# A change to a kernel

A Trainium2 kernel in raw Bass. Each change is traced through the code before it is run; then its result is given, and at the end why.

## The inputs

From the reference program:

~~~python
D_MODEL = 1024
BATCH = 1
SEQ = 1024
DEPTH = 1
HEAD_DIM = 64
N_DIFF_HEADS = 4
DIFF_V_DIM = 2 * HEAD_DIM
N_FOX_HEADS = 8
DIFF_WIDTH = N_DIFF_HEADS * DIFF_V_DIM
FOX_WIDTH = N_FOX_HEADS * HEAD_DIM
MIX_WIDTH = DIFF_WIDTH + FOX_WIDTH
ROT_DIM = HEAD_DIM // 4
ROPE_THETA = 500000.0
Q_BLOCK = 128
DQ_W = N_DIFF_HEADS * 2 * HEAD_DIM
DK_W = N_DIFF_HEADS * 2 * HEAD_DIM
DV_W = DIFF_WIDTH
FQ_W = FOX_WIDTH
FK_W = FOX_WIDTH
FV_W = FOX_WIDTH
FF_W = N_FOX_HEADS
IN_WIDTH = DQ_W + DK_W + DV_W + FQ_W + FK_W + FV_W + FF_W
IN_SPLITS = [DQ_W, DQ_W + DK_W, DQ_W + DK_W + DV_W, DQ_W + DK_W + DV_W + FQ_W,
             DQ_W + DK_W + DV_W + FQ_W + FK_W, DQ_W + DK_W + DV_W + FQ_W + FK_W + FV_W]
N_EXPERTS = 32
TOP_K = 4
D_EXPERT = D_MODEL
SWIGLU_ALPHA = 1.702
SWIGLU_LIMIT = 7.0
MOE_BLOCK = 128
PLE_DIM = 256
NORM_EPS = 1e-5
kernel_name = "hymba_style_diff_fox_moe_block"
_drawn_inputs = setup_inputs
def setup_inputs(seed: int = 0) -> dict:
    key = jax.random.key(seed)
    ks = jax.random.split(key, 24)
    nrm = jax.random.normal
    L, D, E, I = DEPTH, D_MODEL, N_EXPERTS, D_EXPERT
    return {
        "x": nrm(ks[0], (BATCH, SEQ, D), jnp.float32),
        "p": nrm(ks[1], (L, BATCH, SEQ, PLE_DIM), jnp.float32),
        "positions": (jnp.arange(SEQ, dtype=jnp.int32)[None, :]
                      + jax.random.randint(ks[2], (BATCH, 1), 0, 4096, dtype=jnp.int32)),
        "g_attn": 1.0 + 0.02 * nrm(ks[3], (L, D), jnp.float32),
        "w_in": nrm(ks[4], (L, D, IN_WIDTH), jnp.float32) * D ** -0.5,
        "lambda_q1": 0.1 * nrm(ks[5], (L, HEAD_DIM), jnp.float32),
        "lambda_k1": 0.1 * nrm(ks[6], (L, HEAD_DIM), jnp.float32),
        "lambda_q2": 0.1 * nrm(ks[7], (L, HEAD_DIM), jnp.float32),
        "lambda_k2": 0.1 * nrm(ks[8], (L, HEAD_DIM), jnp.float32),
        "g_subln": 1.0 + 0.02 * nrm(ks[9], (L, DIFF_V_DIM), jnp.float32),
        "b_forget": 2.0 + 0.5 * nrm(ks[10], (L, N_FOX_HEADS), jnp.float32),
        "w_out": nrm(ks[11], (L, MIX_WIDTH, D), jnp.float32) * MIX_WIDTH ** -0.5,
        "g_moe": 1.0 + 0.02 * nrm(ks[12], (L, D), jnp.float32),
        "w_router": nrm(ks[13], (L, D, E), jnp.float32) * D ** -0.5,
        "b_router": 0.01 * nrm(ks[14], (L, E), jnp.float32),
        "w_e1": nrm(ks[15], (L, E, D, 2 * I), jnp.float32) * D ** -0.5,
        "b_e1": 0.01 * nrm(ks[16], (L, E, 2 * I), jnp.float32),
        "w_e2": nrm(ks[17], (L, E, I, D), jnp.float32) * I ** -0.5,
        "b_e2": 0.01 * nrm(ks[18], (L, E, D), jnp.float32),
        "g_ple": 1.0 + 0.02 * nrm(ks[19], (L, D), jnp.float32),
        "w_ple_gate": nrm(ks[20], (L, D, D), jnp.float32) * D ** -0.5,
        "w_ple_proj": nrm(ks[21], (L, PLE_DIM, D), jnp.float32) * PLE_DIM ** -0.5,
        "g_final": 1.0 + 0.02 * nrm(ks[22], (D,), jnp.float32),
    }
def setup_inputs(seed=0):
    import zlib
    import numpy as np
    out = dict(_drawn_inputs(seed))
    spreads = {}
    factors = {'lambda_q1': 32.06, 'b_e1': 8.0, 'b_e2': 8.0, 'g_ple': 45.312, 'g_final': 7.969}
    for name, (base, spread) in spreads.items():
        noise = np.random.default_rng([zlib.crc32(name.encode()), seed]).standard_normal(out[name].shape)
        drawn = base * np.exp(spread * noise) if base else spread * noise
        out[name] = __import__('jax').numpy.asarray(drawn.astype(out[name].dtype))
    for name, factor in factors.items():
        out[name] = (out[name] * factor).astype(out[name].dtype)
    return out
~~~

## The kernel

This version passes the check below. Parts that the changes do not touch are left out, as marked.

~~~python
from contextlib import ExitStack
import numpy as np
import concourse.bass as bass
from concourse import mybir
F32 = mybir.dt.float32
F32R = mybir.dt.float32r
I32 = mybir.dt.int32
U32 = mybir.dt.uint32
ALU = mybir.AluOpType
ACT = mybir.ActivationFunctionType
AX = mybir.AxisListType
ds = bass.ds
P = 128
D = 1024
T = 1024
KD = D // P
NT = T // P
# ... lines 18 to 25 left out
E_ = 32
TOPK = 4
# ... lines 28 to 32 left out
NPASS = (T * TOPK + E_ * (BR - 1)) // BR + 1
DQ0, DK0, DV0 = 0, 512, 1024
FQ0, FK0, FV0, FF0 = 1536, 2048, 2560, 3072
TWO_PI_1 = 6.28125
TWO_PI_2 = float(np.float32(2 * np.pi - 6.28125) // np.float32(2.0 ** -21) * 2.0 ** -21)
TWO_PI_3 = 2 * np.pi - 6.28125 - TWO_PI_2
PI_BELOW = 3.1415925
ROUND = 1.5 * 2.0 ** 23
class Steps:
    def __init__(self, eng, sem, start=0):
        self.eng, self.sem, self.start, self.n = eng, sem, start, 0
    def step(self, ins):
        self.n += 1
        ins.then_inc(self.sem, 1)
        self.eng.wait_ge(self.sem, self.start + self.n)
def settle(eng, sem):
    eng.sem_inc(sem("settled"), 1)
def phase_prepare(nc, dram, g, sem):
    with ExitStack() as ctx:
        def sb(name, shape, dt=F32):
            return ctx.enter_context(nc.sbuf_tensor(name, shape, dt))
        def ps(name, shape, dt=F32):
            return ctx.enter_context(nc.psum_tensor(name, shape, dt))
        x_in = [sb(f"x_in{j}", [P, D]) for j in range(2)]
        x_scaled = [sb(f"x_scaled{j}", [P, D]) for j in range(2)]
        squares = [sb(f"squares{j}", [P, D]) for j in range(2)]
        ssq = sb("ssq", [P, 2])
        rstd = sb("rstd", [P, 2])
# ... lines 61 to 69 stand in the diff
        lam_e = sb("lam_e", [P, 2])
        w_f = sb("w_f", [P, KD, N_FOX])
        b_f = sb("b_f", [N_FOX, 1])
        z = sb("z", [N_FOX, T])
        z_e = sb("z_e", [N_FOX, T])
        z_l = sb("z_l", [N_FOX, T])
        ones8 = sb("ones8", [N_FOX, T])
        turned = [ps(f"turned{j}", [P, KD, P]) for j in range(2)]
        z_ps = ps("z_ps", [N_FOX, T])
        xT, ident = g["xT"], g["ident"]
        block = ctx.enter_context(nc.Block())
        @block.sync
# ... lines 82 to 93 stand in the diff
                sp.dma_start(lam_in[:, n, :], dram[name][0].partition_broadcast(P)).then_inc(sem("a_lam"), 16)
            sp.dma_start(g["mask"][:, :], dram["c_mask"]).then_inc(sem("a_mask"), 16)
            sp.dma_start(g["rot"][:, :], dram["c_rot"]).then_inc(sem("a_rot"), 16)
            sp.dma_start(g["gain"][:, 0:1], dram["g_subln"]).then_inc(sem("a_gain"), 16)
            sp.wait_ge(sem("a_negc"), 1)
            sp.dma_start(dram["negc"], z_e[:, :]).then_inc(sem("a_out"), 16)
            sp.wait_ge(sem("a_out"), 16)
            sp.wait_ge(sem("a_mask"), 16)
            sp.wait_ge(sem("a_rot"), 16)
        @block.scalar
        def _(act):
            with act.Fori(0, NT // 2) as i:
                for j in range(2):
# ... lines 107 to 122 stand in the diff
            pool.wait_ge(sem("a_half"), 1)
            with pool.Fori(0, NT // 2) as i:
                for j in range(2):
                    pool.wait_ge(sem("a_mean"), 2 * i + j + 1)
                    nc.gpsimd.tensor_tensor(rstd[:, j:j + 1], rstd[:, j:j + 1], g["minus_half"][:, 0:1], ALU.pow).then_inc(sem("a_rstd"), 1)
        @block.tensor
        def _(pe):
            pe.wait_ge(sem("a_ident"), 16)
            with pe.Fori(0, NT // 2) as i:
                for j in range(2):
                    pe.wait_ge(sem("a_xs"), 2 * i + j + 1)
                    pe.wait_ge(sem("a_turned_free"), 2 * i + j + 1)
                    for k in range(KD):
                        ins = nc.tensor.transpose(turned[j][:, k, :], x_scaled[j][:, k * P:(k + 1) * P], ident[:, :])
                    ins.then_inc(sem("a_turned"), 1)
            pe.wait_ge(sem("a_turned_free"), NT + 2)
            pe.wait_ge(sem("a_wf"), 16)
            for h in range(2):
                for k in range(KD):
                    ins = nc.tensor.matmul(z_ps[:, h * 512:(h + 1) * 512], w_f[:, k, :],
                                           xT[:, k, h * 512:(h + 1) * 512], start=k == 0, stop=k == KD - 1)
            ins.then_inc(sem("a_zps"), 1)
        @block.vector
        def _(dve):
# ... lines 147 to 154 stand in the diff
                    dve.wait_ge(sem("a_rstd"), 2 * i + j + 1)
                    nc.vector.tensor_scalar(x_scaled[j][:, :], x_in[j][:, :], rstd[:, j:j + 1], None,
                                            ALU.mult).then_inc(sem("a_xs"), 1)
                    dve.wait_ge(sem("a_xs"), 2 * i + j + 1)
                    dve.sem_inc(sem("a_x_free"), 1)
                for j in range(2):
                    dve.wait_ge(sem("a_turned"), 2 * i + j + 1)
# ... lines 162 to 167 stand in the diff
            own.step(nc.vector.memset(ones8[:, :], 1.0))
            nc.vector.tensor_scalar(z[:, :], z_ps[:, :], b_f[:, 0:1], None, ALU.add).then_inc(sem("a_z"), 1)
            dve.wait_ge(sem("a_z"), 1)
            nc.vector.scalar_tensor_tensor(z_l[:, :], z[:, :], -1.0, z[:, :], ALU.mult, ALU.min).then_inc(sem("a_z"), 1)
            dve.wait_ge(sem("a_ze"), 1)
            nc.vector.tensor_scalar(z_e[:, :], z_e[:, :], 1.0, None, ALU.add).then_inc(sem("a_z"), 1)
            dve.wait_ge(sem("a_zl"), 1)
            own.step(nc.vector.tensor_scalar(z[:, :], z[:, :], 0.0, None, ALU.min))
            own.step(nc.vector.tensor_tensor(z_l[:, :], z_l[:, :], z[:, :], ALU.subtract))
            nc.vector.tensor_tensor_scan(z_e[:, :], ones8[:, :], z_l[:, :], 0.0, ALU.mult, ALU.add).then_inc(sem("a_negc"), 1)
            dve.wait_ge(sem("a_lam"), 64)
            for n in range(2):
                nc.vector.tensor_tensor_reduce(lam_junk[:, :], lam_in[:, 2 * n, :], lam_in[:, 2 * n + 1, :], 1.0, 0.0,
                                               ALU.mult, ALU.add, lam_s[:, n:n + 1]).then_inc(sem("a_lams"), 1)
                dve.wait_ge(sem("a_lams"), n + 1)
            dve.wait_ge(sem("a_lame"), 1)
            own.step(nc.vector.tensor_tensor(g["neg_lam"][:, :], lam_e[:, 1:2], lam_e[:, 0:1], ALU.subtract))
# ... lines 185 to 205 stand in the diff
    NH = 4
    with ExitStack() as ctx:
        def sb(name, shape, dt=F32):
            return ctx.enter_context(nc.sbuf_tensor(f"{tag}_{name}", shape, dt))
        def ps(name, shape, dt=F32):
            return ctx.enter_context(nc.psum_tensor(f"{tag}_{name}", shape, dt))
        def s(name):
            return sem(f"{tag}_{name}")
        w_qkv = [sb(f"w_qkv{j}", [P, 3, KD, P]) for j in range(2)]
        q_raw = sb("q_raw", [P, T])
        k_raw = sb("k_raw", [P, T])
        qT = sb("qT", [P, T]) if diff else q_raw
        kT = sb("kT", [P, T]) if diff else k_raw
        v = sb("v", [P, NT, P])
        prob = [[sb(f"prob{b}{m}", [P, T]) for m in range(2)] for b in range(2)]
# ... lines 221 to 227 left out
        if not diff:
            negc = [sb(f"negc{m}", [P, T]) for m in range(2)]
            negc_d = [sb(f"negc_d{m}", [P, NT, P]) for m in range(2)]
        score = [ps(f"score{m}", [P, T]) for m in range(2)]
# ... lines 232 to 237 left out
        wr = dram["w_in"][0].rearrange("(k p) n -> p k n", p=P)
        block = ctx.enter_context(nc.Block())
        @block.sync
        def _(sp):
            with sp.Fori(0, NH // 2) as i:
                for j in range(2):
                    sp.wait_ge(s("w_free"), 2 * i + j + 1)
                    for n, c0 in enumerate((q0, k0, v0)):
                        sp.dma_start(w_qkv[j][:, n, :, :], wr[:, :, ds((2 * i + j) * P + c0, P)]).then_inc(s(f"w{j}"), 16)
                    if diff:
                        share = NPASS * BR // NH
                        sp.wait_ge(s("zeros"), 1)
                        sp.dma_start(dram["y"][ds((2 * i + j) * share, share), :].rearrange("(n p) d -> p n d", p=P),
                                     zeros[:, :].unsqueeze(1).broadcast_to([P, share // P, D])).then_inc(s("cleared"), 16)
                    if not diff:
                        sp.wait_ge(s("negc_free"), 2 * i + j + 1)
                        for m in range(2):
                            sp.dma_start(negc[m][:, :], dram["negc"][ds((2 * i + j) * 2 + m, 1), :].broadcast_to([P, T])
# ... lines 256 to 259 left out
        def _(pe):
            pe.sem_inc(s("w_free"), 2)
            with pe.Fori(0, NH // 2) as i:
                for j in range(2):
# ... lines 264 to 272 left out
                    if diff:
                        for n, raw in enumerate((q_raw, k_raw)):
# ... lines 275 to 350 left out
        def _(act):
# ... lines 352 to 354 left out
            with act.Fori(0, NH // 2) as i:
                for j in range(2):
# ... lines 357 to 391 left out
                    out = mixT[:, ds(n_head + (0 if diff else N_DIFF), 1), :].rearrange("p a t -> p (a t)")
# ... lines 393 to 395 left out
        def _(pool):
            if diff:
                nc.gpsimd.memset(zeros[:, :], 0.0).then_inc(s("zeros"), 1)
                with pool.Fori(0, NH // 2) as i:
                    for j in range(2):
                        n_head = 2 * i + j
                        for n, (raw, to) in enumerate(((q_raw, qT), (k_raw, kT))):
                            pool.wait_ge(s("raw"), per_raw * n_head + n + 1)
                            nc.gpsimd.tensor_tensor(to[:, :], raw[:, :], g["cos"][:, :], ALU.mult).then_inc(s("cos"), 1)
                        pool.wait_ge(s("mean"), n_head + 1)
                        nc.gpsimd.tensor_tensor(o_ss[:, :], o_ss[:, :], g["minus_half"][:, :], ALU.pow).then_inc(s("rstd"), 1)
            else:
                pool.sem_inc(s("negc_free"), 1)
                with pool.Fori(0, NH // 2) as i:
                    for j in range(2):
                        n_head = 2 * i + j
                        for m in range(2):
                            pool.wait_ge(s("negc"), 32 * n_head + 32)
                            nc.gpsimd.tensor_tensor(negc_d[m][:, :, :], negc[m][:, :].rearrange("p (a t) -> p a t", t=P),
                                                    g["mask"][:, T - P:T].unsqueeze(1).broadcast_to([P, NT, P]),
                                                    ALU.add).then_inc(s("negc_d"), 1)
        @block.vector
        def _(dve):
# ... lines 419 to 421 left out
            with dve.Fori(0, NH // 2) as i:
                own = Steps(dve, s("dve"), i * per)
                for j in range(2):
                    n_head = 2 * i + j
                    if diff:
                        for n, to in enumerate((qT, kT)):
                            dve.wait_ge(s("rotated"), 2 * n_head + n + 1)
                            own.step(nc.vector.tensor_tensor(prob[0][n][:, :], score[n][:, :], g["sin"][:, :], ALU.mult))
                            dve.wait_ge(s("cos"), 2 * n_head + n + 1)
                            nc.vector.tensor_tensor(to[:, :], to[:, :], prob[0][n][:, :], ALU.add).then_inc(s("roped"), 1)
# ... lines 432 to 456 left out
                    for step in range(NT + 2):
                        if diff and 1 <= step <= NT:
                            normalise(step - 1)
                        if step < NT:
                            width = (step + 1) * P
                            for m in range(2):
# ... lines 463 to 468 left out
                                if diff:
                                    own.step(nc.vector.tensor_tensor_reduce(
                                        p[:, 0:width], score[m][:, 0:width], g["mask"][:, T - width:T], 1.0, 3 * NEG,
# ... lines 472 to 498 left out
                assert own.n == per, own.n
DVE_STEPS_DIFF = 2 * (2 + 3 * NT + 2 * NT + NT + 2)
DVE_STEPS_FOX = 2 * (2 * NT + 2 * (NT - 1) + 3 * NT)
def phase_route(nc, dram, g, sem):
    with ExitStack() as ctx:
        def sb(name, shape, dt=F32):
            return ctx.enter_context(nc.sbuf_tensor(f"c_{name}", shape, dt))
        def ps(name, shape, dt=F32):
            return ctx.enter_context(nc.psum_tensor(f"c_{name}", shape, dt))
        def s(name):
            return sem(f"c_{name}")
        w_out = sb("w_out", [P, KD, D])
        w_r = sb("w_r", [P, KD, E_])
        b_r = sb("b_r", [P, E_])
        g_moe = sb("g_moe", [P, D])
        before = sb("before", [P, P])
        ones = sb("ones", [P, P])
        tokens = sb("tokens", [P, NT], I32)
        zeros = sb("zeros", [P, E_ * T // P], I32)
# ... lines 518 to 526 left out
        squares = [sb(f"squares{j}", [P, D]) for j in range(2)]
        ssq = sb("ssq", [P, 2])
        rstd = sb("rstd", [P, 2])
        logits = sb("logits", [P, E_])
        top = sb("top", [P, 8])
        top_i = sb("top_i", [P, 8], U32)
        top_f = sb("top_f", [P, 8])
        neg_top = sb("neg_top", [P, 1])
        gsum = sb("gsum", [P, 1])
        onehot = sb("onehot", [P, NT, TOPK, E_])
        chosen = sb("chosen", [P, E_])
        chosen_sum = sb("chosen_sum", [P, E_])
        place = sb("place", [P, NT, TOPK])
        place_e = sb("place_e", [P, TOPK, E_])
# ... lines 541 to 547 stand in the diff
        pass_start = sb("pass_start", [P, E_])
        counts = sb("counts", [P, E_])
        ones32 = sb("ones32", [P, E_])
        big = sb("big", [P, NT * TOPK, E_])
        in_pass = sb("in_pass", [1, NPASS, E_])
        in_tmp = sb("in_tmp", [1, NPASS, E_])
        tab = sb("tab", [1, 3, NPASS])
        tab_t = sb("tab_t", [1, NPASS])
        acc = [ps(f"acc{j}", [P, D]) for j in range(2)]
        turned = ps("turned", [P, KD, P])
        rt_ps = ps("rt_ps", [P, E_])
# ... lines 559 to 565 stand in the diff
            for k in range(0, KD, 2):
                sp.dma_start(w_out[:, k:k + 2, :], wr[:, k:k + 2, :]).then_inc(s("w_out"), 16)
            sp.dma_start(w_r[:, :, :], dram["w_router"][0].rearrange("(k p) n -> p k n", p=P)).then_inc(s("w_r"), 16)
            sp.dma_start(b_r[:, :], dram["b_router"][0].partition_broadcast(P)).then_inc(s("w_r"), 16)
            sp.dma_start(g_moe[:, :], dram["g_moe"][0].partition_broadcast(P)).then_inc(s("w_r"), 16)
            sp.dma_start(before[:, :], dram["c_before"]).then_inc(s("w_r"), 16)
            sp.dma_start(tokens[:, :], dram["c_tokens"]).then_inc(s("tokens"), 16)
            sp.wait_ge(s("zeros"), 1)
            sp.dma_start(dram["lists"].rearrange("(p n) a -> p (n a)", p=P), zeros[:, :]).then_inc(s("cleared"), 16)
            with sp.Fori(0, NT // 2) as i:
                for j in range(2):
                    sp.wait_ge(s("x_free"), 2 * i + j + 1)
                    sp.dma_start(x_in[j][:, :], dram["x"][0, ds((2 * i + j) * P, P), :]).then_inc(s(f"x{j}"), 16)
            sp.wait_ge(s("cleared"), 16)
        def pipeline(eng, step):
            step(0, 0)
            with eng.Fori(0, NT // 2 - 1) as i:
                for c in (1, 2):
# ... lines 584 to 586 left out
        def _(pool):
# ... lines 588 to 590 left out
            nc.gpsimd.memset(ones[:, :], 1.0).then_inc(s("ones"), 1)
# ... lines 592 to 598 left out
            def scatter(t):
                pool.wait_ge(s("lists"), t + 1)
                for k in range(TOPK):
# ... lines 602 to 604 left out
            put_stage(0)
            put_stage(1)
            root(0)
            pool.wait_ge(s("cleared"), 16)
            pool.wait_ge(s("tokens"), 16)
            for t in range(NT):
                if t + 2 < NT:
                    put_stage(t + 2)
                if t + 1 < NT:
                    root(t + 1)
                if t:
                    scatter(t - 1)
            scatter(NT - 1)
            pool.wait_ge(s("scattered"), 16 * NT * TOPK)
# ... lines 619 to 633 stand in the diff
            def count(t):
                pe.wait_ge(s("chosen"), t + 1)
                nc.tensor.matmul(pl_ps[:, :], before[:, :], chosen[:, :], start=True, stop=False)
                nc.tensor.matmul(pl_ps[:, :], ones[:, :], chosen_sum[:, :], start=False, stop=True).then_inc(s("place"), 1)
            def step(i, c):
                t, j = 2 * i + c, c % 2
                if c < NT - 1:
                    project(i, c + 1)
                pe.wait_ge(s("hn"), t + 1)
                pe.wait_ge(s("hT"), t + 1)
                for k in range(KD):
                    ins = nc.tensor.transpose(turned[:, k, :], hn[j][:, k * P:(k + 1) * P], ident[:, :])
                ins.then_inc(s("turned"), 1)
                pe.wait_ge(s("turned"), t + 1)
                if c < NT - 1:
                    pe.sem_inc(s("stage_free"), 1)
                if c:
                    count(t - 1)
                pe.wait_ge(s("hT"), t + 2)
                for k in range(KD):
                    ins = nc.tensor.matmul(rt_ps[:, :], hT[j][:, k, :], w_r[:, k, :], start=k == 0, stop=k == KD - 1)
                ins.then_inc(s("logits"), 1)
# ... lines 656 to 661 stand in the diff
            nc.tensor.matmul(pl_ps[:, :], ones[:, :], chosen_sum[:, :], start=True, stop=True).then_inc(s("place"), 1)
        @block.scalar
        def _(act):
            for j in range(2):
                act.sem_inc(s(f"h1_out{j}"), 16)
                act.sem_inc(s(f"hn_out{j}"), 16)
            def squares_of(i, c):
                t, j = 2 * i + c, c % 2
                act.wait_ge(s("h1"), t + 1)
                nc.scalar.activation(squares[j][:, :], h1[j][:, :], ACT.Square, accum_out=ssq[:, j:j + 1]).then_inc(s("ssq"), 1)
                act.dma_start(dram["h1"][ds(t * P, P), :], h1[j][:, :]).then_inc(s(f"h1_out{j}"), 16)
            def store(i, c):
                t, j = 2 * i + c, c % 2
                act.wait_ge(s("hn"), t + 1)
                act.dma_start(dram["hn"][ds(t * P, P), :], hn[j][:, :]).then_inc(s(f"hn_out{j}"), 16)
            def step(i, c):
                t = 2 * i + c
                if c < NT - 1:
                    squares_of(i, c + 1)
                act.wait_ge(s("neg_top"), t + 1)
                nc.scalar.activation(gates[:, ds(t * TOPK, TOPK)], top[:, 0:TOPK], ACT.Exp, bias=neg_top[:, 0:1],
                                     accum_out=gsum[:, 0:1]).then_inc(s("gates"), 1)
                if c < NT - 1:
                    store(i, c + 1)
# ... lines 686 to 692 left out
        def _(dve):
# ... lines 694 to 700 left out
            dve.wait_ge(s("w_r"), 64)
# ... lines 702 to 717 left out
            def choose(i, c):
                t = 2 * i + c
                own = Steps(dve, s("choose"), t * (4 + TOPK + 4))
# ... lines 721 to 728 left out
                for k in range(TOPK):
                    own.step(nc.vector.tensor_scalar(onehot[:, ds(t, 1), k, :].rearrange("p a e -> p (a e)"), experts[:, :],
                                                     top_f[:, k:k + 1], None, ALU.is_equal))
                oh = onehot[:, ds(t, 1), :, :].rearrange("p a k e -> p (a k) e")
# ... lines 733 to 735 left out
                gt = gates[:, ds(t * TOPK, TOPK)]
                own.step(nc.vector.reciprocal(gsum[:, :], gsum[:, :]))
                own.step(nc.vector.tensor_scalar(gt, gt, gsum[:, 0:1], None, ALU.mult))
                own.step(nc.vector.tensor_tensor(place_e[:, :, :], oh, gt.unsqueeze(2).broadcast_to([P, TOPK, E_]), ALU.mult))
                settle(dve, s)
                own.step(nc.vector.tensor_reduce(dense[:, ds(t, 1), :].rearrange("p a e -> p (a e)"),
                                                 place_e[:, :, :].rearrange("p k e -> p e k"), AX.X, ALU.add))
                assert own.n == 4 + TOPK + 4, own.n
            def put(i, c):
                t = 2 * i + c
                own = Steps(dve, s("put"), t * 6)
                oh = onehot[:, ds(t, 1), :, :].rearrange("p a k e -> p (a k) e")
                place_t = place[:, ds(t, 1), :].rearrange("p a k -> p (a k)")
                dve.wait_ge(s("place"), t + 1)
                own.step(nc.vector.tensor_copy(n_tmp[:, :], pl_ps[:, :]))
                own.step(nc.vector.tensor_tensor(place_e[:, :, :], oh, n_tmp[:, :].unsqueeze(1).broadcast_to([P, TOPK, E_]), ALU.mult))
# ... lines 752 to 754 left out
                own.step(nc.vector.scalar_tensor_tensor(row[:, :], top_f[:, 0:TOPK], float(T), place_t, ALU.mult, ALU.add))
                own.step(nc.vector.tensor_copy(lists_i[:, ds(t, 1), :].rearrange("p a k -> p (a k)"), row[:, :]))
                dve.sem_inc(s("lists"), 1)
            def step(i, c):
                t, j = 2 * i + c, c % 2
                dve.wait_ge(s("turned"), t + 1)
                nc.vector.tensor_copy(hT[j][:, :, :], turned[:, :, :]).then_inc(s("hT"), 1)
                if c:
                    put(i, c - 1)
                if c < NT - 1:
                    add(i, c + 1)
                choose(i, c)
                if c < NT - 1:
                    norm(i, c + 1)
# ... lines 769 to 773 left out
            own = Steps(dve, s("dve"))
# ... lines 775 to 778 left out
            for b in range(1, T // BR):
                own.step(nc.vector.tensor_scalar(n_tmp[:, :], counts[:, :], float(b * BR), None, ALU.is_gt))
                own.step(nc.vector.tensor_tensor(n_pass[:, :], n_pass[:, :], n_tmp[:, :], ALU.add))
            own.step(nc.vector.tensor_tensor_scan(pass_end[:, :], ones32[:, :], n_pass[:, :], 0.0, ALU.mult, ALU.add))
            own.step(nc.vector.tensor_tensor(pass_start[:, :], pass_end[:, :], n_pass[:, :], ALU.subtract))
            own.step(nc.vector.tensor_tensor(big[:, :, :], onehot[:, :, :, :].rearrange("p t k e -> p (t k) e"),
                                             pass_start[:, :].unsqueeze(1).broadcast_to([P, NT * TOPK, E_]), ALU.mult))
            own.step(nc.vector.tensor_reduce(first[:, :, :].rearrange("p t k -> p (t k)"), big[:, :, :], AX.X, ALU.add))
            own.step(nc.vector.scalar_tensor_tensor(first[:, :, :], first[:, :, :], float(BR), place[:, :, :], ALU.mult, ALU.add))
# ... lines 788 to 793 left out
            own.step(nc.vector.tensor_tensor(in_pass[:, :, :], in_pass[:, :, :], in_tmp[:, :, :], ALU.subtract))
            for n, values in enumerate((experts, pass_start, counts)):
                own.step(nc.vector.tensor_tensor(in_tmp[:, :, :], in_pass[:, :, :], over(values), ALU.mult))
                own.step(nc.vector.tensor_reduce(tab[:, n, :], in_tmp[:, :, :], AX.X, ALU.add))
            own.step(nc.vector.tensor_tensor(tab_t[:, :], passes[0:1, :], tab[:, 1, :], ALU.subtract))
            own.step(nc.vector.tensor_scalar(tab_t[:, :], tab_t[:, :], float(BR), None, ALU.mult))
            own.step(nc.vector.tensor_tensor(tab[:, 2, :], tab[:, 2, :], tab_t[:, :], ALU.subtract))
            own.step(nc.vector.tensor_scalar(tab[:, 2, :], tab[:, 2, :], 0.0, None, ALU.max))
            own.step(nc.vector.scalar_tensor_tensor(tab[:, 1, :], tab[:, 0, :], float(T), tab_t[:, :], ALU.mult, ALU.add))
            own.step(nc.vector.tensor_scalar(tab[:, 1, :], tab[:, 1, :], float(E_ * T - BR), None, ALU.min))
            own.step(nc.vector.tensor_copy(g["table"][:, 0:3 * NPASS], tab[:, :, :].rearrange("p a n -> p (a n)")))
            own.step(nc.vector.tensor_copy(g["table"][:, 3 * NPASS:], pass_end[0:1, E_ - 1:E_]))
def phase_experts(nc, dram, g, sem):
    with ExitStack() as ctx:
        def sb(name, shape, dt=F32):
            return ctx.enter_context(nc.sbuf_tensor(f"e_{name}", shape, dt))
        def ps(name, shape, dt=F32):
            return ctx.enter_context(nc.psum_tensor(f"e_{name}", shape, dt))
        def s(name):
            return sem(f"e_{name}")
# ... lines 814 to 846 left out
        def expert(eng, p):
            return eng.value_load(table[0:1, ds(p, 1)], min_val=0, max_val=E_ - 1)
        def first_row(eng, p):
            return eng.value_load(table[0:1, ds(p + NPASS, 1)], min_val=0, max_val=E_ * T - BR)
        def rows_left(eng, p):
            return eng.value_load(table[0:1, ds(p + 2 * NPASS, 1)], min_val=0, max_val=T)
# ... lines 853 to 857 left out
        def low(eng, vec, who, p, c):
            eng.wait_ge(s("hi"), C * p + c + 1)
            slot, cols = c % (AHEAD + 1), share[who]
            vec.tensor_tensor(lo[slot][:, :, cols], raw[c % RAW][:, :, cols], hi[slot][:, :, cols].bitcast(F32),
                              ALU.subtract).then_inc(s(f"lo_{who}"), 1)
        @block.sync
        def _(sp):
# ... lines 865 to 868 left out
            with sp.Fori(0, NPASS - 1) as p:
                with sp.If(rows_left(sp, p) > 0):
                    e = expert(sp, p)
                    for c in range(C):
# ... lines 873 to 877 left out
                        sp.dma_start(raw[c % RAW][:, :, :],
                                     src[:, ds(e, 1), half * KH:(half + 1) * KH, n * W:(n + 1) * W].rearrange("p e k n -> p (e k) n")
                                     ).then_inc(s(f"w{c}"), 16)
        @block.gpsimd
        def _(pool):
            pool.sem_inc(s("lo_pool"), C)
            def fetch_numbers(start):
                for b in range(PB):
                    pool.dma_start(rows_i[b][:, :], dram["lists"][ds(start + b * P, P), :]).then_inc(s(f"rows{b}"), 16)
# ... lines 887 to 913 left out
        def _(pe):
# ... lines 915 to 930 left out
            def up(p, c, blocks):
# ... lines 932 to 940 left out
                for b in range(blocks):
                    if half == 0:
                        nc.tensor.matmul(prod[j % 2][:, b, :], sel[:, :], b1[:, j * W:(j + 1) * W], start=True, stop=False)
                    for k in range(KH):
                        for i, (x, w) in enumerate(((xT_hi, w_hi), (xT_hi, w_lo), (xT_lo, w_hi))):
# ... lines 946 to 948 left out
            def down(p, n, blocks):
# ... lines 950 to 957 left out
                for b in range(blocks):
                    for k in range(KH):
                        for i, (a, w) in enumerate(((act_hi, w_hi), (act_hi, w_lo), (act_lo, w_hi))):
# ... lines 961 to 990 left out
        def _(act):
# ... lines 992 to 1007 left out
            with act.Fori(0, NPASS - 1) as p:
                rows = rows_left(act, p)
                y_rows = dram["y"][ds(p * BR, BR), :].rearrange("(b q) d -> q b d", q=P)
# ... lines 1011 to 1061 left out
        def _(dve):
# ... lines 1063 to 1071 left out
            nc.vector.tensor_tensor(b1[E_:2 * E_, :], y[E_:2 * E_, :], b1[E_:2 * E_, :].bitcast(F32), ALU.subtract
                                    ).then_inc(s("b1_split"), 1)
            def select(p):
                e = expert(dve, p)
                for part in range(2):
                    nc.vector.tensor_copy(sel[part * E_:(part + 1) * E_, :],
                                          ident[part * E_:(part + 1) * E_, ds(e + part * E_, 1)].broadcast_to([E_, P])
                                          ).then_inc(s("sel"), 1)
            def low_x(n, b):
                cols = slice(b * P, (b + 1) * P)
                dve.wait_ge(s("xT_hi"), PB * n + b + 1)
                nc.vector.tensor_tensor(xT_lo[:, :, cols], turned[:, :, :], xT_hi[:, :, cols].bitcast(F32),
                                        ALU.subtract).then_inc(s("xT"), 1)
# ... lines 1085 to 1091 left out
            with dve.Fori(0, NPASS - 1) as p:
# ... lines 1093 to 1108 left out
                def low_act(blocks, j):
                    dve.wait_ge(s("act_hi"), G1 * p + j + 1)
                    tiles = slice(FT * j, FT * (j + 1))
                    nc.vector.tensor_tensor(act_lo[:, tiles, 0:blocks, :], act_ps[j % 2][:, :, 0:blocks, :],
                                            act_hi[:, tiles, 0:blocks, :].bitcast(F32), ALU.subtract).then_inc(s("act"), 1)
# ... lines 1114 to 1141 left out
def phase_finish(nc, dram, g, sem, out):
    with ExitStack() as ctx:
        def sb(name, shape, dt=F32):
            return ctx.enter_context(nc.sbuf_tensor(f"z_{name}", shape, dt))
        def ps(name, shape, dt=F32):
            return ctx.enter_context(nc.psum_tensor(f"z_{name}", shape, dt))
        def s(name):
            return sem(f"z_{name}")
        KP = PLE // P
        w_gate = sb("w_gate", [P, KD, D])
# ... lines 1152 to 1155 left out
        y_rows = [sb(f"y_rows{j}", [P, TOPK, D]) for j in range(2)]
# ... lines 1157 to 1181 left out
        def _(sp):
            sp.dma_start(b2[:, :], dram["b_e2"][0]).then_inc(s("b2"), 16)
            def load(i, c):
                t, n, j = 2 * i + c, i + c // 2, c % 2
                sp.wait_ge(s("h1_free"), t + 1)
                sp.dma_start(h1[j][:, :], dram["h1"][ds(t * P, P), :]).then_inc(s(f"h1{j}"), 16)
                sp.wait_ge(s("p_free"), t + 1)
                sp.dma_start(p_in[j][:, :], dram["p"][0, 0, ds(t * P, P), :]).then_inc(s(f"p{j}"), 16)
# ... lines 1190 to 1192 left out
            sp.dma_start(w_gate[:, :, :], dram["w_ple_gate"][0].rearrange("(k p) n -> p k n", p=P)).then_inc(s("w_gate"), 16)
            sp.dma_start(g_final[:, :], dram["g_final"].partition_broadcast(P)).then_inc(s("g_final"), 16)
# ... lines 1195 to 1199 left out
        def _(pool):
            def gather(t):
                if t >= 2:
                    pool.wait_ge(s("h2"), t - 1)
                for k in range(TOPK):
                    nc.gpsimd.indirect_dma_start(out=y_rows[t % 2][:, k, :], out_offset=None, in_=dram["y"],
                                                 in_offset=bass.IndirectOffsetOnAxis(
                                                     ap=g["y_row"][:, t * TOPK + k:t * TOPK + k + 1], axis=0)
# ... lines 1208 to 1231 left out
        def _(pe):
# ... lines 1233 to 1245 left out
            def step(i, c):
                t, n_j, j = 2 * i + c, i + c // 2, c % 2
                if c < NT - 1:
                    turn_dense(i, c + 1)
                pe.wait_ge(s("hn"), t + 1)
                pe.wait_ge(s("hT"), t + 1)
                for k in range(KD):
                    ins = nc.tensor.transpose(turned[:, k, :], hn[j][:, k * P:(k + 1) * P], ident[:, :])
                ins.then_inc(s("h_turned"), 1)
                if c < NT - 1:
                    biases(i, c + 1)
                pe.wait_ge(s(f"p{j}"), 16 * n_j + 16)
                pe.wait_ge(s("proj_free"), t + 1)
                for k in range(KP):
                    ins = nc.tensor.transpose(proj_ps[:, k * P:(k + 1) * P], p_in[j][:, k * P:(k + 1) * P], ident[:, :])
                ins.then_inc(s("p_free"), 1)
                pe.wait_ge(s("pT"), t + 1)
                for n in range(2):
# ... lines 1264 to 1269 stand in the diff
                    for k in range(KD):
                        ins = nc.tensor.matmul(gate_ps[:, n * 512:(n + 1) * 512], hT[j][:, k, :],
                                               w_gate[:, k, n * 512:(n + 1) * 512], start=k == 0, stop=k == KD - 1)
                ins.then_inc(s("gate"), 1)
            pe.wait_ge(s("b2"), 16)
# ... lines 1275 to 1281 stand in the diff
            act.sem_inc(s("sig"), 1)
            def turn_dense(i, c):
                t, j = 2 * i + c, c % 2
                act.wait_ge(s("dense_turned"), t + 1)
                nc.scalar.activation(denseT[j][:, :], bias_ps[0:E_, 0:P], ACT.Copy).then_inc(s("denseT"), 1)
            def turn_p(i, c):
                t, j = 2 * i + c, c % 2
                act.wait_ge(s("p_free"), t + 3)
                nc.scalar.activation(pT[j][:, :, :], proj_ps[:, 0:PLE].rearrange("p (k t) -> p k t", t=P), ACT.Copy
                                     ).then_inc(s("pT"), 1)
            def sum_squares(i, c, of, ready):
                t, j = 2 * i + c, c % 2
                act.wait_ge(s(ready), t + 1)
                nc.scalar.activation(squares[j][:, :], h[j][:, :], ACT.Square, accum_out=stat[j][:, of:of + 1]
# ... lines 1296 to 1300 left out
            def store(i, c):
                t, j = 2 * i + c, c % 2
                act.wait_ge(s("final"), t + 1)
                act.dma_start(out[0, ds(t * P, P), :], result[j][:, :]).then_inc(s(f"out{j}"), 16)
            def step(i, c):
                if c:
                    sigmoid(i, c - 1)
                if c < NT - 1:
                    turn_dense(i, c + 1)
                turn_p(i, c)
                if c:
                    sum_squares(i, c - 1, 1, "h3")
                    store(i, c - 1)
                if c < NT - 1:
                    sum_squares(i, c + 1, 0, "h2")
# ... lines 1316 to 1326 left out
        def _(dve):
# ... lines 1328 to 1331 left out
            def combine(i, c):
                t, n_j, j = 2 * i + c, i + c // 2, c % 2
                own = Steps(dve, s("h2_steps"), t * TOPK)
# ... lines 1335 to 1339 left out
                dve.wait_ge(s(f"y{j}"), 16 * TOPK * n_j + 16 * TOPK)
                for k in range(TOPK):
                    ins = nc.vector.scalar_tensor_tensor(h[j][:, :], y_rows[j][:, k, :], gates[:, ds(t * TOPK + k, 1)],
                                                         h[j][:, :], ALU.mult, ALU.add)
                    if k < TOPK - 1:
# ... lines 1345 to 1368 left out
            def step(i, c):
                turn(i, c)
                if c:
                    finish(i, c - 1)
                if c < NT - 1:
                    combine(i, c + 1)
# ... lines 1375 to 1379 left out
def constants():
    k = np.arange(P)
    ident = np.eye(P, dtype=np.float32)
    mask = np.zeros((P, T), np.float32)
    mask[:, T - P:][k[None, :] > k[:, None]] = NEG
    inv = np.zeros((P, 1), np.float32)
    rot = np.zeros((P, P), np.float32)
    half = ROT // 2
    for h in range(0, P, HD):
        for n in range(half):
            f = np.float32(500000.0) ** np.float32(-2.0 * n / ROT)
# ... lines 1391 to 1393 left out
    before = (k[:, None] < k[None, :]).astype(np.float32)
    tokens = (np.arange(NT)[None, :] * P + k[:, None]).astype(np.int32)
    return {"c_ident": ident, "c_mask": mask, "c_inv_freq": inv, "c_rot": rot, "c_before": before,
            "c_tokens": tokens}
def build(nc, dram, out):
    for name, shape, dt in (("negc", (N_FOX, T), F32), ("h1", (T, D), F32), ("hn", (T, D), F32),
                            ("lists", (E_ * T, 1), I32), ("y", (NPASS * BR, D), F32)):
        dram[name] = nc.dram_tensor(f"scratch_{name}", shape, dt, kind="Internal").ap()
    with ExitStack() as ctx:
        sems = {}
        def sem(name):
            if name not in sems:
                sems[name] = nc.alloc_semaphore(name=name)
            return sems[name]
# ... lines 1408 to 1411 left out
        def sb(name, shape, dt=F32):
            return ctx.enter_context(nc.sbuf_tensor(name, shape, dt))
        g = {"ident": sb("ident", [P, P]), "minus_half": sb("minus_half", [P, NT]), "gates": sb("gates", [P, NT * TOPK]),
             "dense": sb("dense", [P, NT, E_]), "y_row": sb("y_row", [P, NT * TOPK], I32),
             "table": sb("table", [1, 3 * NPASS + 1], I32)}
        with nc.sbuf_tensor("mixT", [P, KD, T], F32) as mixT:
            g["mixT"] = mixT
            with ExitStack() as inner:
                for name, shape in (("xT", [P, KD, T]), ("mask", [P, T]), ("rot", [P, P]), ("gain", [P, 1]),
                                    ("neg_lam", [P, 1]), ("sin", [P, T]), ("cos", [P, T])):
# ... lines 1422 to 1433 left out
_INS = ["x", "p", "positions", "g_attn", "w_in", "lambda_q1", "lambda_k1", "lambda_q2", "lambda_k2",
        "g_subln", "b_forget", "w_out", "g_moe", "w_router", "b_router", "w_e1", "b_e1", "w_e2", "b_e2",
        "g_ple", "w_ple_gate", "w_ple_proj", "g_final"]
def kernel(**inputs):
# ... lines 1438 to 1442 left out
    arrays, dram = {}, {}
    given = {name: _np.ascontiguousarray(inputs[name]) for name in _INS}
    for name in ("g_attn", "g_ple"):
        given[name] = _np.ascontiguousarray(given[name].reshape(KD, P).T)
    for name in ("b_forget", "g_subln"):
        given[name] = _np.ascontiguousarray(given[name].T)
    given.update(constants())
    for name, a in given.items():
        arrays[f"in_{name}_dram"] = a
        dram[name] = nc.dram_tensor(f"in_{name}_dram", a.shape, _mybir.dt.from_np(a.dtype), kind="ExternalInput").ap()
    out = nc.dram_tensor("out_0_dram", (1, T, D), _mybir.dt.float32, kind="ExternalOutput").ap()
# ... lines 1454 to 1456 left out
~~~

## The check

Each version is built for the chip and then run in the instruction-level simulator with its race detector on. The run must end, and the outputs must be finite and agree with the reference within bounds. A version can fail by a data race, a semaphore race, a deadlock, NaN or inf, wrong values, a read of memory that it has not written, or a refusal by the build. The simulator fills memory that was never written with NaN and refuses most reads of bytes that still belong to an earlier tile.

## Change 1, to the kernel above

~~~diff
--- before.py
+++ after.py
@@ -61,9 +61,9 @@
         g_attn = sb("g_attn", [P, KD])
         pos_i = sb("pos_i", [P, T], I32)
         inv_freq = sb("inv_freq", [P, 1])
-        ang = sb("ang", [P, T])
-        turns = sb("turns", [P, T])
-        reduced = sb("reduced", [P, T])
+        ang = sb("ang", [P, P])
+        turns = sb("turns", [P, P])
+        reduced = [sb(f"reduced{n}", [P, T]) for n in range(2)]
         lam_in = sb("lam_in", [P, 4, HD])
         lam_junk = sb("lam_junk", [P, HD])
         lam_s = sb("lam_s", [P, 2])
@@ -82,12 +82,12 @@
         def _(sp):
             sp.dma_start(ident[:, :], dram["c_ident"]).then_inc(sem("a_ident"), 16)
             sp.dma_start(g_attn[:, :], dram["g_attn"]).then_inc(sem("a_g"), 16)
+            sp.dma_start(pos_i[:, :], dram["positions"][0].partition_broadcast(P)).then_inc(sem("a_pos"), 16)
+            sp.dma_start(inv_freq[:, :], dram["c_inv_freq"]).then_inc(sem("a_inv"), 16)
             with sp.Fori(0, NT // 2) as i:
                 for j in range(2):
                     sp.wait_ge(sem("a_x_free"), 2 * i + j + 1)
                     sp.dma_start(x_in[j][:, :], dram["x"][0, ds((2 * i + j) * P, P), :]).then_inc(sem(f"a_x{j}"), 16)
-            sp.dma_start(pos_i[:, :], dram["positions"][0].partition_broadcast(P)).then_inc(sem("a_pos"), 16)
-            sp.dma_start(inv_freq[:, :], dram["c_inv_freq"]).then_inc(sem("a_inv"), 16)
             sp.dma_start(w_f[:, :, :], dram["w_in"][0].rearrange("(k p) n -> p k n", p=P)[:, :, FF0:FF0 + N_FOX]).then_inc(sem("a_wf"), 16)
             sp.dma_start(b_f[:, :], dram["b_forget"]).then_inc(sem("a_bf"), 16)
             for n, name in enumerate(("lambda_q1", "lambda_k1", "lambda_q2", "lambda_k2")):
@@ -107,16 +107,15 @@
                     act.wait_ge(sem(f"a_x{j}"), 16 * i + 16)
                     nc.scalar.activation(squares[j][:, :], x_in[j][:, :], ACT.Square,
                                          accum_out=ssq[:, j:j + 1]).then_inc(sem("a_ssq"), 1)
+            act.wait_ge(sem("a_red"), 1)
+            for to, red in zip((g["sin"], g["cos"]), reduced):
+                nc.scalar.activation(to[:, :], red[:, :], ACT.Sin).then_inc(sem("a_sin"), 1)
             act.wait_ge(sem("a_z"), 2)
             nc.scalar.activation(z_e[:, :], z_l[:, :], ACT.Exp).then_inc(sem("a_ze"), 1)
             act.wait_ge(sem("a_z"), 3)
             nc.scalar.activation(z_l[:, :], z_e[:, :], ACT.Ln).then_inc(sem("a_zl"), 1)
             act.wait_ge(sem("a_lams"), 2)
             nc.scalar.activation(lam_e[:, :], lam_s[:, :], ACT.Exp).then_inc(sem("a_lame"), 1)
-            act.wait_ge(sem("a_red"), 1)
-            nc.scalar.activation(g["sin"][:, :], reduced[:, :], ACT.Sin).then_inc(sem("a_sin"), 1)
-            act.wait_ge(sem("a_red"), 2)
-            nc.scalar.activation(g["cos"][:, :], reduced[:, :], ACT.Sin).then_inc(sem("a_sin"), 1)
         @block.gpsimd
         def _(pool):
             nc.gpsimd.memset(g["minus_half"][:, :], -0.5).then_inc(sem("a_half"), 1)
@@ -147,8 +146,27 @@
             dve.sem_inc(sem("a_x_free"), 2)
             dve.sem_inc(sem("a_turned_free"), 2)
             dve.wait_ge(sem("a_g"), 16)
+            dve.wait_ge(sem("a_pos"), 16)
+            dve.wait_ge(sem("a_inv"), 16)
+            def angles(t):
+                own = Steps(dve, sem("a_rope"), t * 18)
+                a, n_turns = ang[:, :], turns[:, :]
+                own.step(nc.vector.tensor_copy(a, pos_i[:, ds(t * P, P)]))
+                own.step(nc.vector.tensor_scalar(a, a, inv_freq[:, 0:1], None, ALU.mult))
+                for red, quarter in zip(reduced, (0.0, 0.25)):
+                    red = red[:, ds(t * P, P)]
+                    own.step(nc.vector.tensor_scalar(n_turns, a, float(1 / (2 * np.pi)), quarter, ALU.mult, ALU.add))
+                    own.step(nc.vector.tensor_scalar(n_turns, n_turns, ROUND, None, ALU.add))
+                    own.step(nc.vector.tensor_scalar(n_turns, n_turns, ROUND, None, ALU.subtract))
+                    own.step(nc.vector.scalar_tensor_tensor(red, n_turns, -TWO_PI_1, a, ALU.mult, ALU.add))
+                    own.step(nc.vector.scalar_tensor_tensor(red, n_turns, -TWO_PI_2, red, ALU.mult, ALU.add))
+                    own.step(nc.vector.scalar_tensor_tensor(red, n_turns, -TWO_PI_3, red, ALU.mult, ALU.add))
+                    own.step(nc.vector.tensor_scalar(red, red, quarter * 2 * np.pi, None, ALU.add))
+                    own.step(nc.vector.tensor_scalar(red, red, PI_BELOW, -PI_BELOW, ALU.min, ALU.max))
+                assert own.n == 18, own.n
             with dve.Fori(0, NT // 2) as i:
                 for j in range(2):
+                    angles(2 * i + j)
                     dve.wait_ge(sem("a_ssq"), 2 * i + j + 1)
                     nc.vector.tensor_scalar(rstd[:, j:j + 1], ssq[:, j:j + 1], 1.0 / D, EPS, ALU.mult, ALU.add).then_inc(sem("a_mean"), 1)
                 for j in range(2):
@@ -162,6 +180,7 @@
                     nc.vector.tensor_tensor(xT[:, :, ds((2 * i + j) * P, P)], turned[j][:, :, :],
                                             g_attn[:, :].unsqueeze(2).broadcast_to([P, KD, P]),
                                             ALU.mult).then_inc(sem("a_turned_free"), 1)
+            dve.sem_inc(sem("a_red"), 1)
             own = Steps(dve, sem("a_dve"))
             dve.wait_ge(sem("a_zps"), 1)
             dve.wait_ge(sem("a_bf"), 16)
@@ -185,21 +204,6 @@
             own.step(nc.vector.tensor_scalar(g["neg_lam"][:, :], g["neg_lam"][:, :], -LAMBDA_INIT, None, ALU.add))
             dve.wait_ge(sem("a_gain"), 16)
             own.step(nc.vector.tensor_scalar(g["gain"][:, :], g["gain"][:, :], 1.0 - LAMBDA_INIT, None, ALU.mult))
-            dve.wait_ge(sem("a_pos"), 16)
-            dve.wait_ge(sem("a_inv"), 16)
-            own.step(nc.vector.tensor_copy(ang[:, :], pos_i[:, :]))
-            own.step(nc.vector.tensor_scalar(ang[:, :], ang[:, :], inv_freq[:, 0:1], None, ALU.mult))
-            for n, quarter in enumerate((0.0, 0.25)):
-                own.step(nc.vector.tensor_scalar(turns[:, :], ang[:, :], float(1 / (2 * np.pi)), quarter, ALU.mult, ALU.add))
-                own.step(nc.vector.tensor_scalar(turns[:, :], turns[:, :], ROUND, None, ALU.add))
-                own.step(nc.vector.tensor_scalar(turns[:, :], turns[:, :], ROUND, None, ALU.subtract))
-                if n:
-                    dve.wait_ge(sem("a_sin"), 1)
-                own.step(nc.vector.scalar_tensor_tensor(reduced[:, :], turns[:, :], -TWO_PI_1, ang[:, :], ALU.mult, ALU.add))
-                own.step(nc.vector.scalar_tensor_tensor(reduced[:, :], turns[:, :], -TWO_PI_2, reduced[:, :], ALU.mult, ALU.add))
-                own.step(nc.vector.scalar_tensor_tensor(reduced[:, :], turns[:, :], -TWO_PI_3, reduced[:, :], ALU.mult, ALU.add))
-                own.step(nc.vector.tensor_scalar(reduced[:, :], reduced[:, :], quarter * 2 * np.pi, None, ALU.add))
-                nc.vector.tensor_scalar(reduced[:, :], reduced[:, :], PI_BELOW, -PI_BELOW, ALU.min, ALU.max).then_inc(sem("a_red"), 1)
 def phase_attention(nc, dram, g, sem, diff):
     tag = "d" if diff else "f"
     q0, k0, v0 = (DQ0, DK0, DV0) if diff else (FQ0, FK0, FV0)
@@ -541,7 +545,6 @@
         row = sb("row", [P, TOPK])
         lists_i = sb("lists_i", [P, NT, TOPK], I32)
         first = sb("first", [P, NT, TOPK])
-        tmp4 = sb("tmp4", [P, TOPK])
         n_pass = sb("n_pass", [P, E_])
         n_tmp = sb("n_tmp", [P, E_])
         pass_end = sb("pass_end", [P, E_])
@@ -559,7 +562,6 @@
         pl_ps = ps("pl_ps", [P, E_])
         ident, gates, dense = g["ident"], g["gates"], g["dense"]
         block = ctx.enter_context(nc.Block())
-        H = KD // 2
         @block.sync
         def _(sp):
             wr = dram["w_out"][0].rearrange("(k p) n -> p k n", p=P)
@@ -619,15 +621,14 @@
         @block.tensor
         def _(pe):
             pe.sem_inc(s("stage_free"), 2)
-            pe.wait_ge(s("w_out"), 64)
-            pe.wait_ge(s("w_r"), 64)
-            pe.wait_ge(s("ones"), 1)
             def project(i, c):
                 t, j = 2 * i + c, c % 2
                 pe.wait_ge(s("stage"), t + 1)
                 pe.wait_ge(s("x_free"), t + 1)
                 for n in range(2):
                     for k in range(KD):
+                        if c == 0 and n == 0 and k % 2 == 0:
+                            pe.wait_ge(s("w_out"), 16 * (k // 2) + 16)
                         ins = nc.tensor.matmul(acc[j][:, n * 512:(n + 1) * 512], stage[j][:, k, :],
                                                w_out[:, k, n * 512:(n + 1) * 512], start=k == 0, stop=k == KD - 1)
                 ins.then_inc(s("acc"), 1)
@@ -656,6 +657,8 @@
             project(0, 0)
             pe.wait_ge(s("acc"), 1)
             pe.sem_inc(s("stage_free"), 1)
+            pe.wait_ge(s("w_r"), 64)
+            pe.wait_ge(s("ones"), 1)
             pipeline(pe, step)
             count(NT - 1)
             pe.wait_ge(s("chosen"), NT + 1)
@@ -1264,6 +1267,8 @@
                     for k in range(KP):
                         nc.tensor.matmul(proj_ps[:, n * 512:(n + 1) * 512], pT[j][:, k, :],
                                          w_proj[:, k, n * 512:(n + 1) * 512], start=k == 0, stop=k == KP - 1)
+                if c == 0:
+                    pe.wait_ge(s("w_gate"), 16)
                 pe.wait_ge(s("hT"), t + 2)
                 pe.wait_ge(s("sig"), t + 1)
                 for n in range(2):
@@ -1275,7 +1280,6 @@
             turn_dense(0, 0)
             biases(0, 0)
             pe.wait_ge(s("w_proj"), 16)
-            pe.wait_ge(s("w_gate"), 16)
             pipeline(pe, step)
         @block.scalar
         def _(act):
~~~

### Trace

1. Hunks, in order.
 - Prepare buffers: `ang` and `turns` shrink to [P, P]; `reduced` becomes two [P, T] tensors.
 - Prepare sync: the `pos_i` and `inv_freq` DMAs (`a_pos`, `a_inv`) move before the x loop.
 - Prepare scalar: both Sin activations move before the `a_z` work, behind one wait `a_red >= 1`.
 - Prepare vector: `angles(t)`, 18 steps on the new `a_rope`, runs inside the loop; one `sem_inc` of `a_red` follows the loop.
 - Prepare vector end: the old angle block goes, with its waits on `a_pos`, `a_inv`, `a_sin`.
 - Route: `tmp4` and `H` removed.
 - Route tensor: the `w_out >= 64`, `w_r >= 64` and `ones >= 1` waits leave the head. `project` gains partial `w_out` waits; the other two move behind `project(0, 0)`.
 - Finish tensor: `w_gate >= 16` moves into `step` under `c == 0`.

2. Space: the old three angle buffers took 3 x 4096 = 12288 bytes per partition. The new ones take 512 + 512 + 2 x 4096 = 9216. Usage falls, so space closes.

3. Does the step count of `angles` match its base? Two leading steps plus 2 x 8 give 18, equal to `t * 18` and the assert. For t = 0 the waits run 1 to 18; for t = 3 from 55 to 72; for t = 7 from 127 to 144. Each step waits for its own completion, so the in-place chains on `a`, `n_turns` and `red` are ordered. The only incrementer of `a_rope` in the printed lines is this function.

4. Are the operands written before they are read? `pos_i` and `inv_freq` arrive by single DMAs on `a_pos` and `a_inv`, and the vector engine waits 16 on each before the loop. Slices `ds(t * P, P)` for t = 0..7 cover columns 0..1023 of `pos_i` and both `reduced` tensors. The int32 to fp32 copy has both sides [P, P]. `zip(reduced, ...)` starts from the full tensors on each call, so rebinding `red` does no harm.

5. Could Sin read unfinished `reduced` data? `dve.sem_inc(sem("a_red"), 1)` is a sequencer instruction, and the Trainium skill's PSUM page warns that such an increment does not mark completion of earlier engine work. Here every write of `reduced` was followed by a wait on its own completion within `own.step`, so the increment cannot precede them. The two Sin reads use separate tensors, so the removed `a_sin` wait, which guarded reuse of one buffer, has nothing left to guard.

6. Could the reordering in prepare deadlock? Scalar: x loop, then `a_red >= 1`, then `a_z >= 2`. Vector: the loop needs `a_ssq`, `a_rstd`, `a_turned`, none of which depends on Sin. It raises `a_red` before waiting on `a_ze`. Sync issues the position DMAs before its first `a_x_free` wait, so vector's early `a_pos` wait is met. No cycle.

7. Do the deletions of `tmp4` and `H` leave users? No printed line names either after the change; the left-out lines are not shown to use them and the verdict does not rest on them.

8. Does moving `w_r` and `ones` expose a read? `project(0, 0)` reads only `stage[0]` and `w_out`. The first readers of `w_r`, `before` and `ones` are the router matmul and `count`, both in or after `pipeline`. The waits stand before `pipeline(pe, step)`, and `w_r >= 64` is the total of four DMAs (`w_r`, `b_r`, `g_moe`, `before`). Closed.

9. Does the `w_gate` wait still precede its reader? `step(0, 0)` takes the `c == 0` branch before the gate matmuls. The bias and projection matmuls before it read `w_proj`, `b2` and other tensors. Later steps follow on the same queue. Closed.

10. The partial waits in `project`: `if c == 0 and n == 0 and k % 2 == 0: pe.wait_ge(s("w_out"), 16 * (k // 2) + 16)`. `c == 0` holds for `project(0, 0)`; calls from `step` pass `c + 1`, at least 1. The thresholds at k = 0, 2, 4, 6 are 16, 32, 48, 64.

11. The producers: `for k in range(0, KD, 2): sp.dma_start(w_out[:, k:k + 2, :], wr[:, k:k + 2, :]).then_inc(s("w_out"), 16)`. Four DMAs go out from the sync queue with no wait between them, all onto one semaphore. Does 16 mean that the k = 0, 1 pair has landed?

12. The Trainium skill's DMA page says no. Each of up to 16 DMA engines posts its own +1 when its share lands, the engines finish independently, and two in-flight DMAs sharing one semaphore can satisfy a lower threshold with the later one's increments. Here the tiles span 128 partitions, so all 16 engines take part.

13. Numbers: suppose 15 engines finish their share of DMA 0 and one of those also finishes its share of DMA 1. The semaphore reads 16 while the last engine's eight partitions of `w_out[:, 0:2, :]` are unwritten. The matmul for k = 0 then reads them. At 32 and 48 the same mixing is possible; only 64 is unambiguous, and that is what the old head waited for.

14. Could something else order this? `stage >= 1` and `x_free >= 1` come first in `project`. `stage` comes from the pool side, fed by `mixT`; nothing in the printed lines ties it to `w_out` landing. The other shared DMA semaphores printed use totals (such as `a_lam` 64, `w_r` 64, `negc` 32 per head with a `negc_free` gate), so none relies on partial counts of concurrent DMAs.

15. Class of the failure: the wait at 16 can be met by increments of different DMAs, which is a semaphore race. The consequent unordered read of `w_out` against the DMA write is a data race on the same spot, but the ambiguous wait is the root and is present in the structure on every schedule. Wrong values or NaN would follow only with particular timing.

16. Weighing: prepare and finish close under their waits. Route's partial `w_out` waits do not close, and nothing in the printed lines fails earlier. The forecast is that the check stops at the `w_out` waits in `project(0, 0)` with a semaphore race, with a data race on `w_out` as the second possibility.

Verdict before the run: it fails with a semaphore race (chance of passing: 10 in 100).

### Result

The version failed with a semaphore race.

~~~text
SemaphoreRace: PE (I-5067) waits for semaphore $100 c_w_out >= 16, which can be met by SP (I-4875) (incremented it to 16) and also by SP (I-4878) (incremented it to 64): on hardware the wait may pass after either.
~~~

## Trying a fix

Steps 11 to 13 found it: PE's I-5067 is the k = 0 wait at 16 in `project(0, 0)`; SP's I-4875 and I-4878 are likely the first and fourth `w_out` DMAs on `$100 c_w_out`. The repair must give each pair of slices its own semaphore.

~~~diff
--- before.py
+++ after.py
@@ -567,5 +567,5 @@
             wr = dram["w_out"][0].rearrange("(k p) n -> p k n", p=P)
             for k in range(0, KD, 2):
-                sp.dma_start(w_out[:, k:k + 2, :], wr[:, k:k + 2, :]).then_inc(s("w_out"), 16)
+                sp.dma_start(w_out[:, k:k + 2, :], wr[:, k:k + 2, :]).then_inc(s(f"w_out{k // 2}"), 16)
             sp.dma_start(w_r[:, :, :], dram["w_router"][0].rearrange("(k p) n -> p k n", p=P)).then_inc(s("w_r"), 16)
             sp.dma_start(b_r[:, :], dram["b_router"][0].partition_broadcast(P)).then_inc(s("w_r"), 16)
@@ -629,5 +629,5 @@
                     for k in range(KD):
                         if c == 0 and n == 0 and k % 2 == 0:
-                            pe.wait_ge(s("w_out"), 16 * (k // 2) + 16)
+                            pe.wait_ge(s(f"w_out{k // 2}"), 16)
                         ins = nc.tensor.matmul(acc[j][:, n * 512:(n + 1) * 512], stage[j][:, k, :],
                                                w_out[:, k, n * 512:(n + 1) * 512], start=k == 0, stop=k == KD - 1)
~~~

Each wait at k = 0, 2, 4, 6 now counts one DMA's full 16, so no other transfer can meet it. All four waits precede every later `project` on the same queue. Three more semaphores are used, likely within the 256 on the core, of which some are reserved. A left-out wait on `c_w_out` would deadlock, though only the tensor engine is shown to read `w_out`. A second fault hidden in the moved prepare or finish work is possible, but the trace closes those parts, so passing is likely. Chance of passing: 88 in 100.

The patched version passed the check.

The run confirms that each wait on `w_out0` to `w_out3` is unambiguous in the simulator; it was not run on a chip. The patch cures the fault and keeps the early start of `project(0, 0)`, at the price of three more semaphores. "The repair must give each pair of slices its own semaphore" is too strong: the old wait for 64 or a wait between the DMAs would also order them. That no left-out line waits on `c_w_out` was a guess, which the pass bears out. No run tested the other hunks alone.

## Why change 1 failed

The rule follows from the Trainium skill's DMA page: when several DMAs are in flight together on one semaphore with no wait between them, a count below their total does not prove that a given one has landed. Before the change, the single wait for 64 at the head of the tensor queue protected every read of `w_out`. A chip would be exposed too: the matmul for k = 0 could read stale bytes. The page reports such reads on trn2 in another program; for this kernel that is not run.

The trace in hindsight. The forecast of a semaphore race was right, and so was the forecast that the patch would pass. Steps 11 to 13 decided the first.

The patched version keeps the other hunks and passes, which settles the doubts over `angles`, the early Sin, `w_r`, `ones` and `w_gate` for the simulator, though only together. Step 7 rested partly on left-out lines, and step 14 on the unprinted producer of `stage`.

To carry over. When one wait for the total of several DMAs in flight is split into partial waits on the same semaphore, check whether another of those DMAs can supply the lower count; DMAs that stay in flight together and are waited for separately need a semaphore each.
